# A change to a kernel

A Trainium2 kernel in Tile. Each change is traced through the code before it is run; then its result is given, and at the end why.

## The inputs

From the reference program:

~~~python
D_MODEL = 1024
BATCH = 1
SEQ = 2048
DEPTH = 2
N_MIXERS = 2
RMS_EPS = 1e-6
LN_EPS = 1e-5
CHUNK = 128
A_WIDTH = 2 * D_MODEL
A_GROUPS = 8
A_GROUP_DIM = A_WIDTH // A_GROUPS
B_WIDTH = 3 * D_MODEL // 2
B_HEADS = 12
B_HEAD_DIM = B_WIDTH // B_HEADS
CONV_WIDTH = 4
RG_C = 8.0
N_A_LAYERS = (DEPTH + 1) // 2
N_B_LAYERS = DEPTH // 2
kernel_name = "hybrid_sgu_rglru_trunk"
_drawn_inputs = setup_inputs
def setup_inputs(seed: int = 0) -> dict:
    key = jax.random.key(seed)
    ks = jax.random.split(key, 20)
    f32 = jnp.float32
    x = jax.random.normal(ks[0], (BATCH, SEQ, D_MODEL), f32)
    norm_w = 1.0 + 0.05 * jax.random.normal(ks[1], (DEPTH, D_MODEL), f32)
    a_w_in = jax.random.normal(ks[2], (N_A_LAYERS, D_MODEL, 3 * A_WIDTH), f32) * D_MODEL ** -0.5
    a_ln_w = 1.0 + 0.05 * jax.random.normal(ks[3], (N_A_LAYERS, A_WIDTH), f32)
    a_ln_b = 0.02 * jax.random.normal(ks[4], (N_A_LAYERS, A_WIDTH), f32)
    a_w_s = jax.random.normal(ks[5], (N_A_LAYERS, A_GROUPS, CHUNK, CHUNK), f32) * CHUNK ** -0.5
    a_b_s = 1.0 + 0.05 * jax.random.normal(ks[6], (N_A_LAYERS, A_GROUPS, CHUNK), f32)
    a_w_out = jax.random.normal(ks[7], (N_A_LAYERS, A_WIDTH, D_MODEL), f32) * A_WIDTH ** -0.5
    b_w_in = jax.random.normal(ks[8], (N_B_LAYERS, D_MODEL, 2 * B_WIDTH), f32) * D_MODEL ** -0.5
    b_conv_w = jax.random.normal(ks[9], (N_B_LAYERS, CONV_WIDTH, B_WIDTH), f32) * CONV_WIDTH ** -0.5
    b_conv_b = 0.02 * jax.random.normal(ks[10], (N_B_LAYERS, B_WIDTH), f32)
    b_gate_a_w = jax.random.normal(ks[11], (N_B_LAYERS, B_HEADS, B_HEAD_DIM, B_HEAD_DIM), f32) * B_HEAD_DIM ** -0.5
    b_gate_a_b = 0.02 * jax.random.normal(ks[12], (N_B_LAYERS, B_WIDTH), f32)
    b_gate_x_w = jax.random.normal(ks[13], (N_B_LAYERS, B_HEADS, B_HEAD_DIM, B_HEAD_DIM), f32) * B_HEAD_DIM ** -0.5
    b_gate_x_b = 0.02 * jax.random.normal(ks[14], (N_B_LAYERS, B_WIDTH), f32)
    a_c = jax.random.uniform(ks[15], (N_B_LAYERS, B_WIDTH), f32, minval=0.9, maxval=0.999)
    a0 = a_c ** (1.0 / RG_C)
    b_lambda = jnp.log(a0) - jnp.log1p(-a0)
    b_w_out = jax.random.normal(ks[16], (N_B_LAYERS, B_WIDTH, D_MODEL), f32) * B_WIDTH ** -0.5
    norm_f_w = 1.0 + 0.05 * jax.random.normal(ks[17], (D_MODEL,), f32)
    return {
        "x": x, "norm_w": norm_w,
        "a_w_in": a_w_in, "a_ln_w": a_ln_w, "a_ln_b": a_ln_b,
        "a_w_s": a_w_s, "a_b_s": a_b_s, "a_w_out": a_w_out,
        "b_w_in": b_w_in, "b_conv_w": b_conv_w, "b_conv_b": b_conv_b,
        "b_gate_a_w": b_gate_a_w, "b_gate_a_b": b_gate_a_b,
        "b_gate_x_w": b_gate_x_w, "b_gate_x_b": b_gate_x_b,
        "b_lambda": b_lambda, "b_w_out": b_w_out,
        "norm_f_w": norm_f_w,
    }
def setup_inputs(seed=0):
    import zlib
    import numpy as np
    out = dict(_drawn_inputs(seed))
    spreads = {}
    factors = {'a_ln_w': 4.599,
     'a_ln_b': 22.41,
     'a_b_s': 2.999,
     'b_gate_a_b': 55.233,
     'b_gate_x_b': 27.137}
    for name, (base, spread) in spreads.items():
        noise = np.random.default_rng([zlib.crc32(name.encode()), seed]).standard_normal(out[name].shape)
        drawn = base * np.exp(spread * noise) if base else spread * noise
        out[name] = __import__('jax').numpy.asarray(drawn.astype(out[name].dtype))
    for name, factor in factors.items():
        out[name] = (out[name] * factor).astype(out[name].dtype)
    return out
~~~

## The kernel

This version passes the check below. Parts that the changes do not touch are left out, as marked.

~~~python
from contextlib import ExitStack
import numpy as np
import concourse.bass as bass
import concourse.tile as tile
from concourse import mybir
from concourse._compat import with_exitstack
F32 = mybir.dt.float32
F32R = mybir.dt.float32r
AF = mybir.ActivationFunctionType
ALU = mybir.AluOpType
P = 128
D = 1024
S = 2048
AW = 2048
BW = 1536
NH = 12
T = 512
TB = 2 * T
NB = S // TB
RMS_EPS = 1e-6
LN_EPS = 1e-5
C_NA, C_NB, C_NF = 0, 8, 16
C_LNW, C_LNB = 24, 40
C_CW, C_CB = 56, 104
C_GA, C_GX, C_LAM = 116, 128, 140
N_PAR = 152
MADE = (1, 5, 6, 2, 7, 3, 4)
USED = (1, 5, 6, 2, 7, 4, 3)
I_UG, I_AO = 0, 16
N_ITEMS = 24
AG = ((0, 0), (1, 0), (0, 1), (1, 1))
KT = (0, 2, 1, 3, 4, 6, 5, 7)
VG = (
    ((0, ((0,),)), (1, ((0,),)), (0, ((1,),)), (1, ((1,),))),
    (),
)
VP = {0: (1, 2, 6, 5, 7, 3, 4), 2: (1, 5, 6, 3, 7, 2, 4)}
I_V = N_ITEMS
@with_exitstack
def trunk(ctx: ExitStack, tc: tile.TileContext, xT, WI, WV, WB, WO, WG, par, wsT, bs, outT):
    nc = tc.nc
    const = ctx.enter_context(tc.tile_pool(name="const", bufs=1))
    tops = ctx.enter_context(tc.tile_pool(name="tops", bufs=14))
    wops = ctx.enter_context(tc.tile_pool(name="wops", bufs=8))
    raws = ctx.enter_context(tc.tile_pool(name="raws", bufs=4))
    smp = ctx.enter_context(tc.tile_pool(name="smp", bufs=2))
    work = ctx.enter_context(tc.tile_pool(name="work", bufs=12))
    pjp = ctx.enter_context(tc.tile_pool(name="pjp", bufs=3, space=bass.MemoryType.PSUM))
    pbp = ctx.enter_context(tc.tile_pool(name="pbp", bufs=2, space=bass.MemoryType.PSUM))
    def pj(name):
        return pjp.tile([P, 2, T], F32, tag="pj", name=name)
    def pb(name):
        return pbp.tile([P, T], F32, tag="pb", name=name)
    def wk(name):
        return work.tile([P, 1028], F32, tag="wk", name=name)[:, :TB].rearrange(
            "p (a t) -> p a t", a=2
        )
    def sm(name, tag="sm"):
        return smp.tile([P, T], F32, tag=tag, name=name)
    def split(dst, src):
        nc.scalar.copy(dst[:, 0], src)
        nc.vector.tensor_tensor(dst[:, 1], src, dst[:, 0].bitcast(F32), ALU.subtract)
    saved = {}
    made = []
    def wop(name):
        return wops.tile([P, 2, T], F32R, tag="wop", name=name)
    def prep_v(i, k, c):
        st = {}
        def load(j):
            def f():
                st[j] = raws.tile([P, 2, T], F32, tag="raw", name=f"rv{i}_{k}_{j}")
                kt = 8 * c + KT[2 * j]
                nc.sync.dma_start(st[j], WV[kt : kt + 3 : 2].rearrange("k p t -> p k t"))
            return f
        def make(n):
            def f():
                t = wop(f"wv{i}_{k}_{n}")
                split(t, st[n // 2][:, n % 2, :])
                return t
            return f
        return [((i, "v", k, KT[n]), make(n), load(n // 2) if n % 2 == 0 else None)
                for n in range(8)]
    def prep_vs(i):
        st = {}
        def src(h, j, u):
            return 8 * (2 + h) + 2 * u + j
        def two(p, h, j, u):
            def f():
                st[p, u] = raws.tile([P, 2, T], F32, tag="raw", name=f"rs{i}_{p}{u}")
                k = src(h, j, u)
                nc.sync.dma_start(st[p, u], WV[k : k + 3 : 2].rearrange("k p t -> p k t"))
            return f
        def pair(p, *hj, u):
            def f():
                st[p, u] = raws.tile([P, 2, T], F32, tag="raw", name=f"rs{i}_{p}{u}")
                for n, (h, j) in enumerate(hj):
                    nc.sync.dma_start(st[p, u][:, n], WV[src(h, j, u)])
            return f
        def make(p, u):
            def f():
                sub = nc.vector.tensor_tensor
                if p in (5, 7):
                    r = st[p, u]
                else:
                    r = st[p, u - u % 2][:, u % 2]
                if p == 5:
                    if u % 2 == 0:
                        st["s", u] = wk(f"vs{i}_{u}")
                    v = st["s", u - u % 2][:, u % 2]
                    sub(v, r[:, 0], r[:, 1], ALU.add)
                elif p == 6:
                    v = st["s", u - u % 2][:, u % 2]
                    sub(v, v, r, ALU.subtract)
                elif p == 3:
                    v = r
                    sub(v, v, st["s", u - u % 2][:, u % 2], ALU.subtract)
                elif p == 7:
                    v = r[:, 0]
                    sub(v, v, r[:, 1], ALU.subtract)
                else:
                    v = r
                t = wop(f"ws{i}_{p}{u}")
                split(t, v)
                return t
            return f
        units = []
        for p in VP[2]:
            for u in range(4):
# ... lines 129 to 132 left out
                elif u % 2 == 0:
                    get = two(p, *{1: (0, 0), 6: (0, 0), 3: (0, 1), 2: (0, 1), 4: (1, 1)}[p], u)
                else:
                    get = None
                units.append(((i, "vs", 2, p, u), make(p, u), get))
        return units
    def prep_item(i, m, keep=False, use=True, src=lambda m, h: WI[m, h]):
        st = {}
        tag = f"{i}_{m}" if use else f"c{m}"
        def load():
            for h in range(2):
                st[h] = raws.tile([P, 2, T], F32, tag="raw", name=f"raw{tag}_{h}")
                nc.sync.dma_start(st[h], src(m, h))
        def make(p):
            def f():
                lf, rt = st[0], st[1]
                if p == 1:
                    src = lf[:, 0]
                elif p == 5:
                    src = st["s"] = sm(f"s{tag}")
                    nc.vector.tensor_tensor(src, rt[:, 0], rt[:, 1], ALU.add)
                elif p == 6:
                    src = st["s"]
                    nc.vector.tensor_tensor(src, src, lf[:, 0], ALU.subtract)
                elif p == 2:
                    src = lf[:, 1]
                elif p == 7:
                    src = rt[:, 0]
                    nc.vector.tensor_tensor(src, lf[:, 0], src, ALU.subtract)
                elif p == 4:
                    src = rt[:, 1]
                else:
                    src = lf[:, 1]
                    nc.vector.tensor_tensor(src, src, st["s"], ALU.subtract)
                t = wop(f"w{tag}_{p}")
                split(t, src)
                if keep:
                    saved[m, p] = tc.dram_tile([P, 2, T], F32, name=f"keep{m}_{p}")
                    nc.sync.dma_start(saved[m, p], t.bitcast(F32))
                return t
            return f
        return [((i, m, p), make(p), load if p == 1 else None) for p in MADE]
    def load_item(i, m):
        def make(p):
            def f():
                t = wop(f"w{i}_{m}_{p}")
                nc.sync.dma_start(t.bitcast(F32), saved[m, p])
                return t
            return f
        return [((i, m, p), make(p), None) for p in MADE]
    def prep_two(keys, name, src):
        st = {}
        def load():
            st[0] = raws.tile([P, 2, T], F32, tag="raw", name=f"r{name}")
            nc.sync.dma_start(st[0], src)
        def make(k):
            def f():
                t = wop(f"w{name}_{k}")
                split(t, st[0][:, k])
                return t
            return f
        return [(key, make(k), load if k == 0 else None) for k, key in enumerate(keys)]
    def prep_g(i, b):
        st = {}
        def load():
            st[0] = raws.tile([P, 2, T], F32, tag="raw", name=f"rg{i}_{b}")
            nc.sync.dma_start(st[0][:, 0], WG[b])
        def make():
            t = wop(f"wg{i}_{b}")
            split(t, st[0][:, 0])
            return t
        return [((i, "g", b), make, load)]
    def woven(items, more={}):
        out, prev = [], None
        for k, it in enumerate([*items, None]):
            o = {key[2]: (key, f, load) for key, f, load in it} if it else {}
            for p in (1, -4, 5, -3, 6, 2, 7):
                if p > 0 and it:
                    out.append(o[p])
                if p < 0 and prev:
                    out.append(prev[-p])
                out += more.get((k, p), [])
            prev = o
        return out
    ahead = [
        [(None, f, load) for _, f, load in prep_item(0, m, keep=True, use=False)]
        for m in range(I_AO, N_ITEMS)
    ]
    stream = []
    for i in range(NB):
        for k, (c, _) in enumerate(VG[i]):
            units = prep_v(i, k, c)
            stream += units
        if i > 0:
            for p in VP[0]:
                for u in range(4):
                    make = load_item(i, I_V + u)[MADE.index(p)][1]
                    stream.append(((i, "vs", 0, p, u), make, None))
        stream += prep_vs(i)
        more = {}
        if i == 0:
            for k in range(0, 16, 2):
                n = ahead.pop(0)
                more |= {(k, 6): n[:3], (k, 2): n[3:6], (k, 7): n[6:]}
        stream += woven([prep_item(i, m) for m in range(I_UG, I_AO)], more)
        for m in range(I_AO, N_ITEMS):
            stream += load_item(i, m)
        for n in range(NH):
            tile_x, tile_g = (
                prep_two([(i, "b", n, z, u) for u in range(2)], f"b{i}_{n}{z}", WB[n, z])
                for z in range(2)
            )
            if n == 0:
                stream += [tile_x[0], tile_g[0], tile_x[1], tile_g[1]]
                continue
            stream += tile_x
            if i == 0 and n in (1, 3, 5, 7):
                more = [
                    (None, f, load) for _, f, load in prep_item(
                        0, I_V + n // 2, keep=True, use=False,
                        src=lambda m, h: WV[8 * h + 2 * (m - I_V) :][:2].rearrange(
                            "k p t -> p k t"
                        ),
                    )
                ]
                stream += more[:4]
            if n % 2 == 1:
                stream += prep_g(i, n // 2)
            stream += tile_g
            if i == 0 and n in (1, 3, 5, 7):
                stream += more[4:]
        for a, g in AG:
            for r in range(2):
                stream += prep_two(
                    [(i, "o", r, a, g, kk) for kk in range(2)], f"o{i}_{r}{a}{g}", WO[r, g, a]
                )
        for a, g in AG:
            stream += prep_two(
                [(i, "o", 2, a, g, kk) for kk in range(2)], f"o{i}_2{a}{g}", WO[2, g, a]
            )
    assert not ahead
    LOOK, FAR = 4, 8
    ready = {}
    at = {}
    for k, (key, _, _) in enumerate(stream):
        if key is not None:
            at[key] = len(at)
    loads, makes = [0, 0], [0, 0]
    def advance(c, n, f):
        while c[0] < len(stream) and c[1] <= n:
            key, make, load = stream[c[0]]
            f(key, make, load)
            c[0] += 1
            c[1] += key is not None
    def load_one(key, make, load):
        if load is not None:
            load()
    def make_one(key, make, load):
        t = make()
        if key is not None:
            ready[key] = t
    def advance_to(k):
        advance(loads, k, load_one)
    def make_to(k):
        advance(makes, k, make_one)
    def take(key):
        advance_to(at[key] + FAR)
        make_to(at[key] + LOOK)
        return ready.pop(key)
    def mm3(out, sh, sl, mh, ml, first, last):
        for n, (s, m) in enumerate(((sh, mh), (sh, ml), (sl, mh))):
            nc.tensor.matmul(
                out, lhsT=s, rhs=m, start=first and n == 0, stop=last and n == 2,
                skip_group_check=True,
            )
    pp = const.tile([P, N_PAR], F32, name="pp")
    nc.sync.dma_start(pp, par)
    def col(c):
        return pp[:, c : c + 1]
    ones = const.tile([P, P], F32, name="ones")
    eps = const.tile([P, 2], F32, name="eps")
    ident = const.tile([P, P], F32, name="ident")
    halo = const.tile([P, NH, 3], F32, name="halo")
    state = const.tile([P, NH], F32, name="state")
    c8 = const.tile([P, NH], F32, name="c8")
    c8n = const.tile([P, NH], F32, name="c8n")
# ... lines 319 to 358 left out
    def load_sgu(i):
        ts = [wk(f"sgu{i}_{k}") for k in range(3)]
        for d, t in zip(sgu["d"], ts):
            nc.sync.dma_start(t, d)
        sgu[i] = tuple(ts)
# ... lines 364 to 382 left out
    def rsqrt(r, x, m, t, scale, e):
        nc.scalar.activation(m, x, AF.Identity, bias=eps[:, e : e + 1], scale=scale)
        nc.scalar.activation(r, m, AF.Sqrt)
        nc.vector.reciprocal(r, r)
        nc.vector.tensor_tensor(t, r, r, ALU.mult)
        nc.vector.scalar_tensor_tensor(t, t, -0.5, m, ALU.mult, ALU.mult)
        nc.vector.scalar_tensor_tensor(r, t, 1.5, r, ALU.add, ALU.mult)
    class Norm:
        def __init__(self, name):
            self.name, self.acc, self.n = name, None, 0
        def add(self, t, eng=nc.vector):
            for kk in range(2):
                if self.acc is None:
                    self.acc = sm(f"sa_{self.name}", "acc")
                    nc.scalar.activation(self.acc, t[:, kk, :], AF.Square)
                else:
                    q = sm(f"sq_{self.name}_{self.n}")
                    nc.scalar.activation(q, t[:, kk, :], AF.Square)
                    eng.tensor_tensor(self.acc, self.acc, q, ALU.add)
                self.n += 1
        def columns(self):
            st = pb(f"st_{self.name}")
            for n in range(4):
                nc.tensor.matmul(
                    st[:, n : n + 1], lhsT=self.acc[:, n * P : (n + 1) * P], rhs=ones[:, 0:1],
                    start=True, stop=True,
                )
            c = self.c = self.acc[:, 0:12].rearrange("p (k n) -> p k n", k=3)
            rsqrt(c[:, 0], st[:, 0:4], c[:, 1], c[:, 2], 1.0 / D, 0)
            return c[:, 0]
        def row(self, r):
            d = sm(f"nd_{self.name}")
            b = pb(f"bc_{self.name}")
            for n in range(4):
                ns = slice(n * P, (n + 1) * P)
                nc.vector.tensor_scalar(d[:, ns], ident, self.c[:, 0, n : n + 1], None, ALU.mult)
                nc.tensor.matmul(b[:, ns], lhsT=ones, rhs=d[:, ns], start=True, stop=True)
            nc.scalar.copy(r, b)
        def finish(self, r):
            self.columns()
            self.row(r)
    xv = xT.rearrange("(g k a p) t -> g a p k t", g=2, k=2, a=2, p=P)
    ov = outT.rearrange("(g k a p) t -> g a p k t", g=2, k=2, a=2, p=P)
    def span(i, th):
        return slice(i * TB + th * T, i * TB + (th + 1) * T)
    QUADS = [(a, th, g) for g in range(2) for th in range(2) for a in range(2)]
    def load_x(i, th, what):
        out = {}
        for g in range(2):
            for a in range(2):
                t = wk(f"{what}{i}_{a}{th}{g}")
                nc.sync.dma_start(t, xv[g, a][:, :, span(i, th)])
                out[a, th, g] = t
        return out
    def top(name):
        return tops.tile([P, 2, 2, T], F32R, tag="top", name=name)
    def top_of(name, src):
        t = top(name)
        split(t, src)
        return t
    class Sums:
        def __init__(self, name, q, have=None):
            self.name, self.q, self.o = name, q, dict(have or {})
        def make(self, *ps):
            q = self.q
            for p in ps:
                d, x, y = {
                    1: ((0, 0), None, None),
                    5: ((0, 0), (0, 1), (0, 0)),
                    6: ((0, 0), (1, 1), (0, 0)),
                    2: ((1, 0), None, None),
                    7: ((0, 1), (1, 1), (0, 1)),
                    4: ((1, 0), (1, 0), (0, 0)),
                    3: ((1, 1), None, None),
                }[p]
                if x is not None:
                    nc.vector.tensor_tensor(q[d], q[x], q[y], ALU.subtract)
                if p not in self.o:
                    self.o[p] = top_of(f"{self.name}_{p}", q[d])
            return self.o
    class Pair:
        def __init__(self, i, m, tp, outs, c21, finish):
            self.i, self.m, self.tp, self.outs = i, m, tp, outs
            self.c21, self.finish = c21, finish
            self.id = f"{i}_{m}"
        def mm(self, p, out, first):
            w = take((self.i, self.m, p))
            for n in range(4):
                ws = slice(n * P, (n + 1) * P)
                t = self.tp[n // 2][p]
                mm3(
                    out, w[:, 0, ws], w[:, 1, ws], t[:, 0, n % 2, :], t[:, 1, n % 2, :],
                    first and n == 0, n == 3,
                )
        def p1(self):
            self.J = pj(f"J{self.id}")
            self.mm(1, self.J[:, 0], True)
            self.oa, self.ob = self.outs()
            nc.scalar.copy(self.oa[:, 0], self.J[:, 0])
        def p5(self):
            self.mm(5, self.J[:, 1], True)
        def p6(self):
            self.mm(6, self.J[:, 0], False)
            nc.scalar.copy(self.oa[:, 1], self.J[:, 0])
        def p2(self):
            y = pb(f"Y{self.id}")
            self.mm(2, y, True)
            nc.vector.tensor_tensor(self.oa[:, 0], self.oa[:, 0], y, ALU.add)
        def p7(self):
            self.mm(7, self.J[:, 0], False)
            nc.scalar.copy(self.ob[:, 1], self.J[:, 0])
            nc.vector.tensor_tensor(self.ob[:, 1], self.ob[:, 1], self.J[:, 1], ALU.add)
        def p4(self):
            self.mm(4, self.J[:, 0], False)
            self.c21(self.ob[:, 0], self.J[:, 0])
        def p3(self):
            self.mm(3, self.J[:, 1], False)
            nc.vector.tensor_tensor(self.oa[:, 1], self.oa[:, 1], self.J[:, 1], ALU.add)
            self.finish(self.oa, self.ob)
    def run_pairs(pairs, hooks):
        prev = None
        for k, q in enumerate([*pairs, None]):
            steps = []
            if q is not None:
                steps.append(q.p1)
            if prev is not None:
                steps.append(prev.p4)
            if q is not None:
                steps.append(q.p5)
            if prev is not None:
                steps.append(prev.p3)
            if q is not None:
                steps += [q.p6, q.p2, q.p7]
            for n, f in enumerate(steps):
                f()
                for g in hooks.get((k, n), ()):
                    g()
            prev = q
    def out_round(i, m0, tp, x, after=None, orders=(MADE, MADE)):
        for g in range(2):
            acc = {}
            def mm(p, out, first):
                w = take((i, m0 + g, p))
                for n in range(2):
                    for kk in range(2):
                        ws = slice((2 * n + kk) * P, (2 * n + kk + 1) * P)
                        mm3(
                            out[:, n], w[:, 0, ws], w[:, 1, ws], tp[p][:, 0, kk, :],
                            tp[p][:, 1, kk, :], first and kk == 0, kk == 1,
                        )
            for p in orders[g]:
                z = "Z" if p in (5, 3) else "Y" if p == 2 else "X"
                new = z not in acc
                if new:
                    acc[z] = pj(f"{z}{i}_{m0 + g}")
                mm(p, acc[z], new)
                a, th = {1: (0, 0), 5: (1, 1), 6: (0, 1), 2: (0, 0), 7: (1, 1), 3: (0, 1), 4: (1, 0)}[p]
                t = x[a, th, g]
                nc.vector.tensor_tensor(t, t, acc[z], ALU.add)
                for f in (after or {}).get((g, p), ()):
                    f()
    def load_y(name, yd):
        q = {}
        def get():
            for a in range(2):
                t = tops.tile([P, 2, 2, T], F32, tag="top", name=f"{name}_{a}")
                nc.sync.dma_start(t, yd[a].rearrange("h p k t -> p h k t"))
                for th in range(2):
                    q[a, th] = t[:, th]
        return get, Sums(name, q)
    def y_tile(name):
        return tc.dram_tile([2, 2, P, 2, T], F32, name=name)
    def spill_y(yd, j, a, t):
        nc.sync.dma_start(yd[a].rearrange("h p k t -> p h k t")[:, :, j % 2, :], t)
    def a_values(i, bt, tp, step, hv=None, r=None):
        vd = [tc.dram_tile([8, P, T], F32, name=f"vd{i}_{c}") for c in range(4)]
        stats = const.tile([P, 8, 4, 6], F32, tag="bn", name=f"bn{i}")
        def mm(b, kt, w, tt, out):
            n, a = kt // 2, kt % 2
            b = b[a, tt // 4][n // 2]
            ts = slice((tt % 4) * P, (tt % 4 + 1) * P)
            mm3(
                out, b[:, 0, n % 2, ts], b[:, 1, n % 2, ts], w[:, 0], w[:, 1], kt == KT[0],
                kt == KT[-1],
            )
        def evict(c, tt, srcs, rs):
            t = wk(f"v{i}_{c}_{tt}")
            if len(srcs) == 1 and rs is None:
                nc.scalar.activation(t, srcs[0], AF.Gelu_apprx_tanh)
            else:
                for k in range(2):
                    src = srcs[k] if len(srcs) > 1 else srcs[0][:, k]
                    nc.scalar.activation(
                        t[:, k], src, AF.Gelu_apprx_tanh,
                        scale=1.0 if rs is None else rs[:, tt + k : tt + k + 1],
                    )
            for k in range(2):
                nc.vector.bn_stats(stats[:, tt + k, c, :], t[:, k])
            nc.sync.dma_start(vd[c][tt : tt + 2].rearrange("k p t -> p k t"), t)
        for k, (c, turns) in enumerate(VG[i]):
            w, n = {}, 0
            raw = hv is not None and k < 2
            for ths in turns:
                tts = [4 * th + t for th in ths for t in range(4)]
                acc = [pj(f"pv{i}_{k}_{n}{q}") for q in range(min(len(tts) // 2, 3))]
                last = [pb(f"pv{i}_{k}_{n}{q}") for q in range(len(tts) - 2 * len(acc))]
                for kt in KT:
                    if kt not in w:
                        w[kt] = take((i, "v", k, kt))
                    for q, tt in enumerate(tts):
                        out = acc[q // 2][:, q % 2] if q < 2 * len(acc) else last[q - 2 * len(acc)]
                        mm(hv if raw else bt, kt, w[kt], tt, out)
                    step(k, n)
                    n += 1
                rs = r() if raw else None
                for q in range(len(acc)):
                    evict(c, tts[2 * q], [acc[q]], rs)
                if last:
                    evict(c, tts[-2], last, rs)
        def products(c0, p, into=None):
            first = into is None
            if into is None:
                if p != 1:
                    a = pj(f"pz{i}_{c0}{p}")
                    into = [a[:, 0], a[:, 1], *(pb(f"pz{i}_{c0}{p}{q}") for q in range(2))], a
                else:
                    a = [pj(f"px{i}_{c0}{p}{q}") for q in range(2)]
                    into = [a[q // 2][:, q % 2] for q in range(4)], a
# ... lines 611 to 621 left out
        def v_tiles(c, th):
            return [wk(f"v{i}_{c}_{th}{q}") for q in range(2)]
        def pieces(ts, o, x):
            if x:
                return [(ts[q], o[1][q]) for q in range(2)]
            return [(ts[0], o[1]), (ts[1][:, 0], o[0][2]), (ts[1][:, 1], o[0][3])]
        def keep(ts, o, x):
            for t, b in pieces(ts, o, x):
                nc.scalar.copy(t, b)
        def plus(ts, o, x):
            for t, b in pieces(ts, o, x):
                nc.vector.tensor_tensor(t, t, b, ALU.add)
        def done(c, th, ts, src=None):
            for q in range(2):
                t, tt = ts[q], 4 * th + 2 * q
                nc.scalar.activation(t, t if src is None else src[q], AF.Gelu_apprx_tanh)
                for k in range(2):
                    nc.vector.bn_stats(stats[:, tt + k, c, :], t[:, k])
                nc.sync.dma_start(vd[c][tt : tt + 2].rearrange("k p t -> p k t"), t)
        for c0 in (2,) if VG[i] else (0, 2):
            v = {}
            for p in VP[c0]:
                if p == 1:
                    X = products(c0, 1)
                    v[1, 1] = v_tiles(c0, 0)
                    keep(v[1, 1], X, True)
                elif p == 2:
                    Z = products(c0, 2)
                    plus(v[1, 1], Z, False)
                    done(c0, 0, v[1, 1])
                elif p == 5:
                    Z = products(c0, 5)
                    v[2, 2] = v_tiles(c0 + 1, 1)
                    keep(v[2, 2], Z, False)
                    if (1, 2) in v:
                        plus(v[1, 2], Z, False)
                        Z = None
# ... lines 659 to 662 left out
                elif p == 3:
                    Z = products(c0, 3, Z)
                    plus(v[1, 2], Z, False)
                    done(c0, 1, v[1, 2])
                elif p == 7:
                    products(c0, 7, X)
                    plus(v[2, 2], X, True)
                    done(c0 + 1, 1, v[2, 2])
                else:
                    products(c0, 4, X)
                    done(c0 + 1, 0, v_tiles(c0 + 1, 0), X[1])
        mv = const.tile([P, 8, 2], F32, tag="mv", name=f"mv{i}")
        for tt in range(8):
            nc.vector.bn_aggr(mv[:, tt, :], stats[:, tt].rearrange("p a b -> p (a b)"))
        rs = const.tile([P, 4, 8], F32, tag="rstd", name=f"rstd{i}")
        rsqrt(rs[:, 0], mv[:, :, 1], rs[:, 1], rs[:, 2], 1.0, 1)
        nc.vector.scalar_tensor_tensor(
            rs[:, 3], mv[:, :, 0], -1.0, rs[:, 0], ALU.mult, ALU.mult
        )
        return vd, rs
    def a_gates(i, tp, values):
        vd, rs = values
        wc, *b2 = sgu[i]
        wcv = wc.rearrange("p a t -> p (a t)").rearrange("p (g t) -> p g t", t=P)
        yd = [y_tile(f"ya{i}_{r}") for r in range(4)]
        u, v, s = {}, {}, {}
        def load_v(j):
            v[j] = []
            for th in range(2):
                t = wk(f"vl{i}_{j}_{th}")
                tv = t.rearrange("p a t -> p (a t)").rearrange("p (n c) -> p n c", c=256)
                cs = slice((j % 2) * 256, (j % 2 + 1) * 256)
                nc.sync.dma_start(
                    tv, vd[j // 2][4 * th : 4 * th + 4, :, cs].rearrange("n p c -> p n c")
                )
                v[j].append(tv)
        def norm_v(j, th):
            for n in range(4):
                tt, tv = 4 * th + n, v[j][th]
                nc.scalar.activation(
                    tv[:, n], tv[:, n], AF.Identity, bias=rs[:, 3, tt : tt + 1],
                    scale=rs[:, 0, tt : tt + 1],
                )
        def spatial(j, cc):
            t = wk(f"sp{i}_{j}_{cc}")
            bias = b2[j // 4].rearrange("p a (g t) -> p (a g) t", t=P)
            k = (2 * j + cc) % 8
            for th in range(2):
                pS = pb(f"ps{i}_{j}_{cc}{th}")
                for n in range(4):
                    nc.tensor.matmul(
                        pS[:, n * P : (n + 1) * P], lhsT=v[j][th][:, n, cc * P : (cc + 1) * P],
                        rhs=wcv[:, j, :], start=True, stop=True,
                    )
                nc.vector.scalar_tensor_tensor(
                    t[:, th].rearrange("p (n t) -> p n t", t=P),
                    pS.rearrange("p (n t) -> p n t", t=P), col(C_LNW + 2 * j + cc),
                    bias[:, k : k + 1, :].broadcast_to([P, 4, P]), ALU.mult, ALU.add,
                )
            nc.vector.tensor_tensor(u[j][cc], u[j][cc], t, ALU.mult)
        def outs(name):
            return lambda: (wk(f"{name}a"), wk(f"{name}b"))
        def act(f):
            return lambda dst, src: nc.scalar.activation(dst, src, f)
        def end_u(j):
            def f(oa, ob):
                nc.scalar.activation(oa, oa, AF.Gelu_apprx_tanh)
                nc.scalar.activation(ob[:, 1], ob[:, 1], AF.Gelu_apprx_tanh)
                u[j] = (oa, ob)
            return f
        def end_g(j):
            def f(oa, ob):
                nc.scalar.activation(ob[:, 1], ob[:, 1], AF.Silu)
                nc.scalar.activation(oa, oa, AF.Silu)
                for cc, t in ((1, ob), (0, oa)):
                    nc.vector.tensor_tensor(u[j][cc], u[j][cc], t, ALU.mult)
                    spill_y(yd[j // 2], j, cc, u[j][cc])
            return f
        pairs, hooks = [], {}
        load_v(0)
        for j in range(8):
            pairs.append(Pair(
                i, I_UG + 2 * j, tp, outs(f"u{i}_{j}"), act(AF.Gelu_apprx_tanh), end_u(j)
            ))
            pairs.append(Pair(
                i, I_UG + 2 * j + 1, tp, outs(f"g{i}_{j}"), act(AF.Silu), end_g(j)
            ))
            k = 2 * j + 1
            for th in range(2):
                hooks.setdefault((k - 1, 2 + 2 * th), []).append(lambda j=j, th=th: norm_v(j, th))
            hooks[k, 4] = [lambda j=j: spatial(j, 0)]
            hooks[k, 6] = [lambda j=j: spatial(j, 1)]
            if j < 7:
                hooks[k, 6].append(lambda j=j: load_v(j + 1))
        run_pairs(pairs, hooks)
        return yd
    class Head:
        def __init__(self, i, n, gw, yd):
            self.i, self.n, self.id = i, n, f"{i}_{n}"
            self.gw, self.yd = gw, yd
        def flat(self, t):
            return t.rearrange("p a t -> p (a t)")
        def conv(self, px, rb):
            n = self.n
            xb = work.tile([P, 1028], F32, tag="wk", name=f"xb{self.id}")
            nc.vector.tensor_tensor(
                xb[:, 3 : 3 + TB].rearrange("p (a t) -> p a t", a=2), px, rb, ALU.mult
            )
            nc.gpsimd.tensor_copy(xb[:, 0:3], halo[:, n, :])
            nc.gpsimd.tensor_copy(halo[:, n, :], xb[:, TB : TB + 3])
            xc = self.xc = wk(f"xc{self.id}")
            xf = self.flat(xc)
            nc.scalar.activation(
                xf, xb[:, 3 : 3 + TB], AF.Identity, bias=col(C_CB + n), scale=col(C_CW + 4 * n + 3)
            )
            for k in range(3):
                nc.vector.scalar_tensor_tensor(
                    xf, xb[:, k : k + TB], col(C_CW + 4 * n + k), xf, ALU.mult, ALU.add
                )
            self.ch = work.tile([P, 2, T], F32R, tag="wk", name=f"xch{self.id}")
            self.cl = work.tile([P, 2, T], F32R, tag="wk", name=f"xcl{self.id}")
            nc.scalar.copy(self.ch, xc)
            nc.vector.tensor_tensor(self.cl, xc, self.ch.bitcast(F32), ALU.subtract)
        def silu(self, pg, rb):
            self.sg = wk(f"sg{self.id}")
            nc.vector.tensor_tensor(self.sg, pg, rb, ALU.mult)
            nc.scalar.activation(self.sg, self.sg, AF.Silu)
        def gates(self):
            n = self.n
            if n % 2 == 0:
                self.gw[0] = take((self.i, "g", n // 2))
            w = self.gw[0]
            ps = [pj(f"pr{self.id}"), [pb(f"pi{self.id}{th}") for th in range(2)]]
            for g in range(2):
                o = (2 * (n % 2) + g) * P
                for th in range(2):
                    mm3(
                        ps[g][:, th] if g == 0 else ps[g][th], w[:, 0, o : o + P],
                        w[:, 1, o : o + P], self.ch[:, th], self.cl[:, th], True, True,
                    )
            self.r, self.gi = wk(f"r{self.id}"), wk(f"gi{self.id}")
            nc.scalar.activation(self.r, ps[0], AF.Sigmoid, bias=col(C_GA + n))
            for th in range(2):
                nc.scalar.activation(self.gi[:, th], ps[1][th], AF.Sigmoid, bias=col(C_GX + n))
        def decay(self):
            n, r, q = self.n, self.r, self.xc
            nc.vector.tensor_tensor(self.gi, self.gi, self.xc, ALU.mult)
            self.a = wk(f"a{self.id}")
            nc.scalar.activation(self.a, r, AF.Exp, scale=c8[:, n : n + 1])
            nc.scalar.activation(r, r, AF.Tanh, scale=c8n[:, n : n + 1])
            nc.scalar.activation(q, self.a, AF.Square)
            nc.vector.scalar_tensor_tensor(r, q, 1.0, r, ALU.add, ALU.mult)
        def scan(self):
            n, gi = self.n, self.gi
            r, a, q, g = (self.flat(t) for t in (self.r, self.a, self.xc, gi))
            nc.scalar.activation(r, r, AF.Sqrt)
            nc.vector.tensor_tensor(g, g, r, ALU.mult)
            nc.vector.tensor_tensor_scan(q, a, g, state[:, n : n + 1], ALU.mult, ALU.add)
            nc.gpsimd.tensor_copy(state[:, n : n + 1], q[:, TB - 1 : TB])
            nc.vector.tensor_tensor(self.sg, self.xc, self.sg, ALU.mult)
            spill_y(self.yd[n // 4], n // 2, n % 2, self.sg)
    def b_branch(i, hb, rb, hooks):
        yd = [y_tile(f"yb{i}_{r}") for r in range(3)]
        gw = {}
        heads = [Head(i, n, gw, yd) for n in range(NH)]
        def proj(out, n, z, us=(0, 1)):
            for u in us:
                w = take((i, "b", n, z, u))
                for a, th in ((0, 0), (1, 1), (0, 1), (1, 0)):
                    t = hb[a, th, u]
                    for kk in range(2):
                        o = (2 * kk + a) * P
                        mm3(
                            out[:, th], w[:, 0, o : o + P], w[:, 1, o : o + P], t[:, 0, kk],
                            t[:, 1, kk], u == 0 and a == th and kk == 0,
                            u == 1 and a != th and kk == 1,
                        )
        def after(n, k):
            for f in hooks.get((n, k), ()):
                f()
        for n in range(NH):
            px = pj(f"px{i}_{n}")
            if n == 0:
                pg = pj(f"pg{i}_{n}")
                for u in range(2):
                    proj(px, n, 0, (u,))
                    proj(pg, n, 1, (u,))
                    if u == 0:
                        after(0, 0)
            else:
                proj(px, n, 0)
                heads[n - 1].gates()
# ... lines 855 to 864 left out
    def load_yb(i, r, yd):
        out = {}
        for a in range(2):
            t = tops.tile([P, 2, 2, T], F32, tag="top", name=f"yr{i}_{r}{a}")
            nc.sync.dma_start(t, yd[r][a].rearrange("h p k t -> p h k t"))
            for th in range(2):
                out[a, th] = top_of(f"yb{i}_{r}{a}{th}", t[:, th])
        return out
    def b_out(i, rs, y, x, hooks):
        w = {}
        def mm(r, a, g, th, out):
            for kk in range(2):
                if (r, a, g, kk) not in w:
                    w[r, a, g, kk] = take((i, "o", r, a, g, kk))
                t = w[r, a, g, kk]
                for j in range(4):
                    yt = y[r][j % 2, th]
                    o = j * P
                    mm3(
                        out[:, kk], t[:, 0, o : o + P], t[:, 1, o : o + P], yt[:, 0, j // 2],
                        yt[:, 1, j // 2], r == rs[0] and j == 0, r == rs[-1] and j == 3,
                    )
        groups = [[(a, g, th) for th in range(2)] for a, g in AG]
        for k, group in enumerate(groups):
            out = {q: pj(f"po{i}_{rs[0]}{k}{q[2]}") for q in group}
            for r in rs:
                for q in group:
                    mm(r, *q, out[q])
            for a, g, th in group:
                t = x[a, th, g]
                nc.vector.tensor_tensor(t, t, out[a, g, th], ALU.add)
            for f in hooks.get(k, ()):
                f()
    def b_close(i, y, x, nm):
# ... lines 899 to 901 left out
        def products(k, a, g):
            th, o, n = parts[k]
            out = pj(f"pc{i}_{k}{a}{g}")
            for kk in range(2):
                if (a, g, kk) not in w:
                    w[a, g, kk] = take((i, "o", 2, a, g, kk))
                t = w[a, g, kk]
# ... lines 909 to 919 left out
            else:
                m = AG.index((a, g))
                if m == 0:
                    s = sq[k] = smp.tile([P, T], F32, tag="acc", name=f"sac{k}")
                else:
                    s = sq[k, m] = sm(f"sqc{k}{m}")
                nc.scalar.activation(s.rearrange("p (k t) -> p k t", k=2), t, AF.Square)
                if m in (1, 2):
                    nc.vector.tensor_tensor(sq[k], sq[k], s, ALU.add)
        def sums(k):
            st[k] = pb(f"stc{k}")
            for q in range(2):
                for n, (s, kk) in enumerate((s, kk) for s in (sq[k], sq[k, 3]) for kk in range(2)):
                    o = kk * (T // 2) + q * P
                    nc.tensor.matmul(
                        st[k][:, q : q + 1], lhsT=s[:, o : o + P], rhs=ones[:, 0:1],
                        start=n == 0, stop=n == 3,
                    )
        def finish(k):
            th, o, n = parts[k]
            if k == 0:
                rb = sm("rc", "rb")
                nm.finish(rb)
            else:
                c = sm(f"cc{k}", "rb")[:, 0:12].rearrange("p (k n) -> p k n", k=3)
                rsqrt(c[:, 0, :2], st[k][:, 0:2], c[:, 1, :2], c[:, 2, :2], 1.0 / D, 0)
# ... lines 946 to 961 left out
        for k in range(3):
            for m, (a, g) in enumerate(AG):
                products(k, a, g)
                if k > 0 and m == 0:
# ... lines 966 to 970 left out
    def store(i, th, x, rb):
        for g in range(2):
            for a in range(2):
                t = x[a, th, g]
                for kk in range(2):
                    c = C_NF + 4 * g + 2 * kk + a
                    nc.vector.scalar_tensor_tensor(
                        t[:, kk], t[:, kk], col(c), rb, ALU.mult, ALU.mult
                    )
                nc.sync.dma_start(ov[g, a][:, :, span(i, th)], t)
    class Half:
        def __init__(self, i, th):
            self.i, self.th, self.x = i, th, {}
        def load(self, in_tops=False):
            i, th = self.i, self.th
            if not in_tops:
                self.x = load_x(i, th, "xa")
                return
            for g in range(2):
                t = tops.tile([P, 2, 2, T], F32, tag="top", name=f"xt{i}_{g}")
                for a in range(2):
                    nc.sync.dma_start(t[:, a], xv[g, a][:, :, span(i, th)])
                    self.x[a, th, g] = t[:, a]
        def norm(self, eng=nc.vector):
            i, th = self.i, self.th
            nm = Norm(f"a{i}_{th}")
            for g in range(2):
                for a in range(2):
                    nm.add(self.x[a, th, g], eng)
            self.r = sm(f"ra{i}_{th}", "rb")
            nm.finish(self.r)
        def scale(self):
            for g in range(2):
                for a in range(2):
                    t = self.x[a, self.th, g]
                    for kk in range(2):
                        c = C_NA + 4 * g + 2 * kk + a
                        nc.vector.scalar_tensor_tensor(
                            t[:, kk], t[:, kk], col(c), self.r, ALU.mult, ALU.mult
                        )
        def split(self, bt):
            for g in range(2):
                for a in range(2):
                    bt.setdefault((a, self.th), []).append(
                        top_of(f"b{self.i}_{a}{self.th}{g}", self.x[a, self.th, g])
                    )
    first, second = Half(0, 0), Half(0, 1)
    bt, hv = {}, {}
    nm0 = Norm("a0_0")
    for n, (a, g) in enumerate(AG):
        t = first.x[a, 0, g] = wk(f"xa0_{a}0{g}")
        o = top(f"hv{a}{g}")
        hv.setdefault((a, 0), []).append(o)
        src = xv[g, a][:, :, span(0, 0)]
        for kk in range(2):
# ... lines 1026 to 1041 left out
    for i in range(NB):
        tpa = {}
        def new_sums(i, g, have, hs):
            hx = hs[0].x | hs[1].x
            q = {(a, th): hx[a, th, g] for a in range(2) for th in range(2)}
            tpa[g] = Sums(f"ha{i}_{g}", q, have)
        def sums(g, *ps):
            if g in tpa:
                tpa[g].make(*ps)
                return
            have = {1: bt[0, 0][g], 2: bt[1, 0][g], 3: bt[1, 1][g]}
            new_sums(0, g, have, (first, second))
            tpa[g].make(*ps)
        def step(k, n, u=0, c0=0):
# ... lines 1056 to 1074 left out
            if n == "s":
# ... lines 1076 to 1079 left out
                if (k, u) == (7, 0):
                    if i == 0:
                        setup_sgu()
                    else:
                        load_sgu(i)
                return
# ... lines 1086 to 1112 left out
        values = a_values(
            i, bt, tpa, step, hv if i == 0 else None, lambda: nm0.c[:, 0],
        )
        yd = a_gates(i, [tpa[0].o, tpa[1].o], values)
# ... lines 1117 to 1126 left out
            def f():
                t = x[a, th, g]
                nc.sync.dma_start(xd[a, th, g], t)
                o = hb[a, th, g] = top(f"hb{i}_{a}{th}{g}")
                for kk in range(2):
                    w = col(C_NB + 4 * g + 2 * kk + a)
                    nc.scalar.activation(o[:, 0, kk], t[:, kk], AF.Copy, scale=w)
                    nc.vector.scalar_tensor_tensor(
                        o[:, 1, kk], t[:, kk], w, o[:, 0, kk].bitcast(F32), ALU.mult, ALU.subtract
                    )
                nm[th].add(t)
            return f
        after = {
            (g, p): [ready_b(g, a, th)]
            for g in range(2)
            for p, a, th in ((2, 0, 0), (7, 1, 1), (3, 0, 1), (4, 1, 0))
        }
        for r in range(4):
            tp = sy.o
            if r < 3:
                get, sy = load_y(f"ya{i}_{r + 1}", yd[r + 1])
                hooks = {(0, 4): [get]}
            else:
                hooks = after
            out_round(i, I_AO + 2 * r, tp, x, hooks)
            if r < 3:
                sy.make(*USED)
        rb = tops.tile([P, 2, 2, T], F32, tag="top", name=f"rbb{i}")[:, 0]
        def finish_b():
            for th in range(2):
                nm[th].finish(rb[:, th])
        y = {}
        def get_y(r, i=i, y=y):
            def f():
                y[r] = load_yb(i, r, yd)
            return f
# ... lines 1163 to 1167 left out
        def reload(*keys, i=i, x=x, xd=xd):
            def f():
                for k in keys:
                    x[k] = wk(f"xr{i}_{k[0]}{k[1]}{k[2]}")
                    nc.sync.dma_start(x[k], xd[k])
            return f
        def add_f(a, g, th, nf=nf, x=x):
            return lambda: nf[th].add(x[a, th, g])
        def end_f(th, i=i, x=x, nf=nf):
            def f():
                r = sm(f"rf{i}_{th}", "rb")
                nf[th].finish(r)
                store(i, th, x, r)
            return f
        def end_tail(tail=tail):
            tail.gates()
            tail.decay()
            tail.scan()
        y[1] = load_yb(i, 1, yd)
        xk = [(a, th, g) for a, g in AG for th in range(2)]
        reload(*xk[:2])()
        hooks = {0: [end_tail, reload(*xk[2:])], 1: [get_y(2)]}
        if not last:
            first, second, bt = Half(i + 1, 0), Half(i + 1, 1), {}
            hooks[2] = [first.load, lambda: second.load(True)]
            hooks[3] = [lambda: first.norm(), lambda: second.norm()]
        b_out(i, (0, 1), y, x, hooks)
        if last:
            b_close(i, y[2], x, nf[0])
        else:
            hooks = {k: [add_f(a, g, th) for th in range(2)] for k, (a, g) in enumerate(AG)}
            for k, f in (
                (0, first.scale), (0, lambda: first.split(bt)), (2, second.scale),
            ):
                hooks[k].append(f)
            b_out(i, (2,), y, x, hooks)
        if not last:
            pending = [end_f(0), end_f(1)]
def pack(a_w_in, a_w_out, b_w_in, b_gate_a_w, b_gate_x_w, b_w_out):
    win, wout = a_w_in[0], a_w_out[0]
    def quarters(w):
        m = w.shape[1] // 256
        return w.reshape(4, 2, P, m, 2, P).transpose(3, 4, 2, 1, 0, 5).reshape(m, 2, P, 2, 512)
    def outs(w):
        r = w.shape[0] // 512
        v = w.reshape(r, 2, 2, P, 2, 2, 2, P)
        return v.transpose(0, 4, 6, 3, 2, 5, 1, 7).reshape(2 * r, 2, P, 2, 512)
# ... lines 1215 to 1227 left out
def kernel(x, norm_w, a_w_in, a_ln_w, a_ln_b, a_w_s, a_b_s, a_w_out,
# ... lines 1229 to 1232 left out
    def cols(a):
        return np.asarray(a).reshape(-1, P).T
# ... lines 1235 to 1258 left out
    args = [
        nc.dram_tensor(k, a.shape, mybir.dt.from_np(a.dtype), kind="ExternalInput").ap()
        for k, a in arrays.items()
    ]
    args.append(nc.dram_tensor("outT", (D, S), F32, kind="ExternalOutput").ap())
# ... lines 1264 to 1268 left out
~~~

## The check

Each version is built for the chip and then run in the instruction-level simulator with its race detector on. The run must end, and the outputs must be finite and agree with the reference within bounds. A version can fail by a data race, a semaphore race, a deadlock, NaN or inf, wrong values, a read of memory that it has not written, or a refusal by the build. The simulator fills memory that was never written with NaN and refuses most reads of bytes that still belong to an earlier tile. Tile gives a tile its slot at its first write; tiles of one tag take their slots in the order in which the code first writes them, while other ready work may be reordered; a deadlock over slots is found when the kernel is built.

## Change 1, to the kernel above

~~~diff
--- before.py
+++ after.py
@@ -36,6 +36,7 @@
 )
 VP = {0: (1, 2, 6, 5, 7, 3, 4), 2: (1, 5, 6, 3, 7, 2, 4)}
 I_V = N_ITEMS
+STEPS = (1, 5, -4, 6, 2, -3, 7)
 @with_exitstack
 def trunk(ctx: ExitStack, tc: tile.TileContext, xT, WI, WV, WB, WO, WG, par, wsT, bs, outT):
     nc = tc.nc
@@ -206,7 +207,7 @@
         out, prev = [], None
         for k, it in enumerate([*items, None]):
             o = {key[2]: (key, f, load) for key, f, load in it} if it else {}
-            for p in (1, -4, 5, -3, 6, 2, 7):
+            for p in STEPS:
                 if p > 0 and it:
                     out.append(o[p])
                 if p < 0 and prev:
@@ -233,7 +234,7 @@
         if i == 0:
             for k in range(0, 16, 2):
                 n = ahead.pop(0)
-                more |= {(k, 6): n[:3], (k, 2): n[3:6], (k, 7): n[6:]}
+                more |= {(k, -3 if k else 2): n[:4], (k, 7): n[4:]}
         stream += woven([prep_item(i, m) for m in range(I_UG, I_AO)], more)
         for m in range(I_AO, N_ITEMS):
             stream += load_item(i, m)
@@ -502,21 +503,15 @@
     def run_pairs(pairs, hooks):
         prev = None
         for k, q in enumerate([*pairs, None]):
-            steps = []
-            if q is not None:
-                steps.append(q.p1)
-            if prev is not None:
-                steps.append(prev.p4)
-            if q is not None:
-                steps.append(q.p5)
-            if prev is not None:
-                steps.append(prev.p3)
-            if q is not None:
-                steps += [q.p6, q.p2, q.p7]
-            for n, f in enumerate(steps):
-                f()
+            n = 0
+            for p in STEPS:
+                which = q if p > 0 else prev
+                if which is None:
+                    continue
+                getattr(which, f"p{abs(p)}")()
                 for g in hooks.get((k, n), ()):
                     g()
+                n += 1
             prev = q
     def out_round(i, m0, tp, x, after=None, orders=(MADE, MADE)):
         for g in range(2):
@@ -750,7 +745,7 @@
             k = 2 * j + 1
             for th in range(2):
                 hooks.setdefault((k - 1, 2 + 2 * th), []).append(lambda j=j, th=th: norm_v(j, th))
-            hooks[k, 4] = [lambda j=j: spatial(j, 0)]
+            hooks[k, 5] = [lambda j=j: spatial(j, 0)]
             hooks[k, 6] = [lambda j=j: spatial(j, 1)]
             if j < 7:
                 hooks[k, 6].append(lambda j=j: load_v(j + 1))
~~~

### Trace

1. Hunks in order.
 - `STEPS = (1, 5, -4, 6, 2, -3, 7)`: a module constant.
 - `woven`: iterates `STEPS` in place of `(1, -4, 5, -3, 6, 2, 7)`. Alters the order of wop, raw and sm tiles for items 0..15.
 - `more`: the kept items' seven units are cut 4+3 (was 3+3+1) and attached after step -3 (after 2 for k=0) and after 7.
 - `run_pairs`: order from `STEPS`, with a counter `n` for hooks. Touches `J` (tag pj), `Y` (tag pb), `oa`/`ob` (tag wk).
 - `a_gates`: `spatial(j, 0)` moves from hook (k, 4) to (k, 5).

2. Names and counter. `getattr(which, f"p{abs(p)}")` reaches p1, p5, p4, p6, p2, p3, p7, and all are methods of `Pair`. For k=0, `prev` is None, so the steps are p1, p5, p6, p2, p7 with n=0..4. For k=1..15, n=0..6 are p1, p5, p4', p6, p2, p3', p7, where a prime marks the previous pair. For k=16 only p4' and p3' run, n=0,1. Hook keys run from k=0 to 15, so none is lost at 16, and (15, 5) and (15, 6) exist.

3. Does the take order still match the stream? `woven` emits `o[p]` for p>0 and `prev[-p]` for p<0 from the same tuple, with the same skips at k=0 and k=16. First trip: 1, 5, 6, 2, 7 of item 0. Then 1, 5 of item 1, 4 of item 0, 6, 2 of item 1, 3 of item 0, 7 of item 1. Last: 4, 3 of item 15. `take((self.i, self.m, p))` asks for exactly this sequence, so wop tiles are consumed in the order they are written.

4. Is PSUM read at the right partial sum? `J` is [P, 2, 512] fp32: one 2 KiB bank per half. Half 0 receives p1 (start), p6, p7, p4; half 1 receives p5 (start), then p3. Each pair still runs p1, p5, p6, p2, p7, then p4, p3 in the next trip. The p7 eviction adds `self.J[:, 1]` when it holds p5 alone, since p3 comes later. p6 does not start a group, so it adds to p1's bits; p5's start clears a different bank, and the Trainium skill's PSUM page says `first_mm` clears only the bank it writes. The copies at p1 and p6 precede the next matmul into half 0 in code, and Tile orders same-bank accesses within a tensor across engines. Values agree with the earlier order.

5. Are there enough PSUM slots? J of pair k lives from p1 to p3 one trip later; at p1 of k+1 two are live, and at p1 of k+2 the older is gone. The tag has three. `Y` has one reader directly after it, and `spatial` takes one `pb` at a time, each with its own reader; two slots suffice.

6. Does `spatial(j, 0)` find `u[j]`? It is set by `end_u`, called from p3 of pair 2j, which is now step n=5 of trip 2j+1. The hook runs after `getattr(...)()` and before `n += 1`, so hook (k, 5) sees it. At the old index 4 (p2 now) the dictionary key would be missing; the moved index prevents that. `end_g(j)` runs at step 5 of trip 2j+2, after both spatial hooks at trip 2j+1, steps 5 and 6. For j=7 it runs in trip 16.

7. `norm_v` hooks keep indices 2 and 4 of trip 2j. For trip 0 these are p6 and p7, for later even trips p4' and p2. `load_v(j)` was issued at (2j-1, 6), or before `run_pairs` for j=0, and `spatial` comes a trip later. The hooks read no pair output, so they remain in order.

8. Do in-place sources in `prep_item` survive? Item order is 1, 5, 6, 2, 7, 4, 3. p5 reads `rt[:, 0]` before p7 overwrites it; p6 reads `lf[:, 0]`, which nobody overwrites; p2 reads `lf[:, 1]` before p3 subtracts into it; p3 needs `st["s"]` after p6; p4 reads `rt[:, 1]`, untouched. Kept items use `MADE` with 4 last, also sound.

9. raws, four slots, two per item. At 1(k) item k-1 still owes 4 and 3: 2+2=4. A kept item c loads after 3(k-1), when only item k holds two: 4. It finishes `n[4:]` = 7, 3, 4 before 1(k+1): again 4. For k=0 it loads after 2(0), with no previous item. Had it been attached after 6(k), item k-1 would still hold `lf` and the total would be 5; the -3 key avoids this. Loads run FAR ahead in code, but every make that frees a needed slot precedes, in make order, the first make that reads the new raw.

10. sm, two slots. s(k-1) lives until 3(k-1), s(k) from 5(k): two. c's 5 comes after 3(k-1): s(k) and s(c). c's 3 precedes 5(k+1), which then coexists with s(k). The count never reaches three. `a_gates` takes no other sm tile.

11. wops, eight slots. `make_to(at[key] + LOOK)` keeps at most five keyed tiles in hand, and kept tiles are freed by their own DMA. Could a load waiting for raws sit ahead of those keep DMAs and block them? Through one kept item the writes are c1, c5, c6, c2, 7(k), c7, c3, c4: eight tiles, which fit even if none of the keeps has drained and 7(k) is not yet taken. Earlier keyed tiles are freed by matmuls that require no keep.

12. Kept DRAM tiles. Eight even k pop eight `ahead` entries, so `assert not ahead` holds. `n[:4]` and `n[4:]` cover all seven pieces, and `more.get((k, p), [])` is consulted even where a step is skipped. The last is made in trip 14, and `load_item` for 16..23 follows all of `woven`, so `saved[m, p]` exists and Tile tracks the write before the read.

13. wk, twelve slots. Delaying p3' holds the previous pair longer. At trip 2j: sgu 3, u(j-1) 2, g(j-1) 2, v(j) 2, then the new `oa`: 10. `ob` is first written at p7, after `end_g`; even with none of these freed the count is 11. Trip 2j+1: sgu 3, u 2, v 2, g's `oa` 1, one sp tile: 9; `ob` 10. `load_v(j+1)` adds two: at most 12, and v(j) is freed by `spatial`, which depends on neither. No wait closes on itself.

14. Left-out lines (`step`, parts of `a_values`, `products`, the x load around `a_gates`) cannot be checked. Printed make order before trip 0 starts 1, 5, 6 as it did, so the handover from them is little changed.

15. Weighing: no fault is found. The riskiest new access is `u[j][cc]` in `spatial(j, 0)`, closed by `hooks[k, 5]` running right after p3' calls `end_u`; next is the kept item's raw pair, closed by the -3 key. The forecast is that the version builds, ends and agrees with the reference; the residual risk is a slot deadlock involving unseen lines.

Verdict before the run: it passes the check (chance of passing: 88 in 100).

### Result

The version passed the check. It also gave the right result on a Trainium2 chip.

## Why change 1 passed

A near version deadlocked:

~~~text
DeadlockException: Deadlock detected!
Tile rawc17_1_1725 (needed by I-1726, InstDMACopy from kernel.py::146) is waiting for a slot of tag 'raw' of pool 'raws' (bufs=4); all of that tag's slots are held by raw0_1_0_1444, raw0_2_0_1645, raw0_2_1_1647, rawc17_0_1723.
If the tiles on a line above must be live at the same time, raise bufs= for their tag or give some of them another tag.
  line 1259, in kernel: with tile.TileContext(nc) as tc:
~~~

From that version to this one:

~~~diff
--- before.py
+++ after.py
@@ -235,5 +235,5 @@
             for k in range(0, 16, 2):
                 n = ahead.pop(0)
-                more |= {(k, 6): n[:3], (k, 2): n[3:6], (k, 7): n[6:]}
+                more |= {(k, -3 if k else 2): n[:4], (k, 7): n[4:]}
         stream += woven([prep_item(i, m) for m in range(I_UG, I_AO)], more)
         for m in range(I_AO, N_ITEMS):
~~~

The easiest break was raw slots. `raws` has `bufs=4`, and every item fills two. In the kernel before the change, `woven` used `(1, -4, 5, -3, 6, 2, 7)`: unit 3 of item k-1, the last reader of its `lf`, came before unit 6 of item k, so a kept item attached at `(k, 6)` found two slots free. The new `STEPS` moves -3 behind 6 and 2.

The near version kept `(k, 6): n[:3]`. At k=0 no previous item exists. At k=2 the kept item is c17, and the message lists the holders: `raw0_1_0` (item 1's `lf`, unit 3 still to come), `raw0_2_0`, `raw0_2_1` and `rawc17_0`. `rawc17_1` needs a fifth. Unit 5 of c17 reads that tile and precedes unit 3 of item 1 in make order, so nothing frees a slot.

The line `more |= {(k, -3 if k else 2): n[:4], (k, 7): n[4:]}` puts the kept item after unit 3: two slots for item k plus two for c17 make four. `n[4:]` ends with units 3 and 4, the last readers of the kept halves, before unit 1 of item k+1. The deciding rule, four slots of tag `raw` held until the last reader while the makes first write their `wop` tiles in code order, comes from the code, the message and the rule on slots given under the check.

The trace in hindsight. The forecast was right. Step 9 decided it: with the attachment after 6(k), "item k-1 would still hold `lf` and the total would be 5", which is what the near version's message lists. Step 10's sm count holds too; by the same count the near order would also want three `sm` tiles in two slots, not run as a separate failure. Step 13 takes three sgu tiles for the first pass, where `setup_sgu` is left out, and step 14 names other unseen lines. The passing run settles the doubts of steps 11 and 13 over `wop` and `wk` slots for this build, and the chip's right result agrees with step 4: each pair still adds its products in the same order.

To carry over. When a change reorders interleaved units that share a slot-limited tag, recount the live tiles at each point where extra units are attached, and check that the last reader of an older tile comes before the first make that needs its slot.
